# A change to a kernel

A Trainium2 kernel in Tile. Each change is traced through the code before it is run; then its result is given, and at the end why.

## The inputs

From the reference program:

~~~python
D_MODEL = 1024
BATCH = 1
SEQ = 512
DEPTH = 1
D_MIX = D_MODEL
D_LRU = D_MIX // 2
LRU_BLOCKS = 8
LRU_BLOCK = D_LRU // LRU_BLOCKS
CONV_WIDTH = 4
LRU_C = 8.0
N_HEADS = 8
N_KV_HEADS = 2
GQA_GROUP = N_HEADS // N_KV_HEADS
HEAD_DIM = (D_MIX - D_LRU) // N_HEADS
D_ATTN = N_HEADS * HEAD_DIM
WINDOW = 128
BLOCK_Q = 128
D_FF = 2816
RMS_EPS = 1e-6
D_IN = 2 * D_LRU + (N_HEADS + 2 * N_KV_HEADS) * HEAD_DIM
MASK_VALUE = -1e30
kernel_name = "hybrid_rglru_swa_sink_macaron"
_drawn_inputs = setup_inputs
def setup_inputs(seed: int = 0) -> dict:
    key = jax.random.key(seed)
    ks = jax.random.split(key, 32)
    f32 = jnp.float32
    def nrm(k, shape, scale):
        return jax.random.normal(k, shape, f32) * scale
    def gain(k, n):
        return 1.0 + 0.05 * jax.random.normal(k, (DEPTH, n), f32)
    u = jax.random.uniform(ks[13], (DEPTH, D_LRU), f32, 0.9, 0.999)
    return {
        "x": jax.random.normal(ks[0], (BATCH, SEQ, D_MODEL), f32),
        "ffn1_pre_g": gain(ks[1], D_MODEL),
        "ffn1_w_gu": nrm(ks[2], (DEPTH, D_MODEL, 2 * D_FF), D_MODEL ** -0.5),
        "ffn1_w_down": nrm(ks[3], (DEPTH, D_FF, D_MODEL), D_FF ** -0.5),
        "ffn1_post_g": gain(ks[4], D_MODEL),
        "mix_pre_g": gain(ks[5], D_MODEL),
        "w_in": nrm(ks[6], (DEPTH, D_MODEL, D_IN), D_MODEL ** -0.5),
        "conv_w": nrm(ks[7], (DEPTH, CONV_WIDTH, D_LRU), CONV_WIDTH ** -0.5),
        "conv_b": nrm(ks[8], (DEPTH, D_LRU), 0.01),
        "w_rg": nrm(ks[9], (DEPTH, LRU_BLOCKS, LRU_BLOCK, LRU_BLOCK), LRU_BLOCK ** -0.5),
        "b_rg": nrm(ks[10], (DEPTH, D_LRU), 0.01),
        "w_ig": nrm(ks[11], (DEPTH, LRU_BLOCKS, LRU_BLOCK, LRU_BLOCK), LRU_BLOCK ** -0.5),
        "b_ig": nrm(ks[12], (DEPTH, D_LRU), 0.01),
        "lru_lambda": jnp.log(u) - jnp.log1p(-u),
        "sinks": nrm(ks[14], (DEPTH, N_HEADS), 1.0),
        "g_lru_out": gain(ks[15], D_LRU),
        "g_attn_out": gain(ks[16], D_ATTN),
        "w_o": nrm(ks[17], (DEPTH, D_MIX, D_MODEL), D_MIX ** -0.5),
        "mix_post_g": gain(ks[18], D_MODEL),
        "ffn2_pre_g": gain(ks[19], D_MODEL),
        "ffn2_w_gu": nrm(ks[20], (DEPTH, D_MODEL, 2 * D_FF), D_MODEL ** -0.5),
        "ffn2_w_down": nrm(ks[21], (DEPTH, D_FF, D_MODEL), D_FF ** -0.5),
        "ffn2_post_g": gain(ks[22], D_MODEL),
    }
def setup_inputs(seed=0):
    import zlib
    import numpy as np
    out = dict(_drawn_inputs(seed))
    spreads = {}
    factors = {'conv_b': 2.778, 'b_rg': 39.638, 'b_ig': 28.127, 'ffn2_post_g': 3.582}
    for name, (base, spread) in spreads.items():
        noise = np.random.default_rng([zlib.crc32(name.encode()), seed]).standard_normal(out[name].shape)
        drawn = base * np.exp(spread * noise) if base else spread * noise
        out[name] = __import__('jax').numpy.asarray(drawn.astype(out[name].dtype))
    for name, factor in factors.items():
        out[name] = (out[name] * factor).astype(out[name].dtype)
    return out
~~~

## The kernel

This version passes the check below. Parts that the changes do not touch are left out, as marked.

~~~python
from contextlib import ExitStack
import concourse.bass as bass
import concourse.tile as tile
from concourse import mybir
from concourse.masks import make_identity
from concourse._compat import with_exitstack
F32 = mybir.dt.float32
F32R = mybir.dt.float32r
U8 = mybir.dt.uint8
AF = mybir.ActivationFunctionType
ALU = mybir.AluOpType
AX = mybir.AxisListType
P = 128
T = 512
NB = T // P
D = 1024
KD = D // P
F = 2816
FC = F // P
C = 512
KC = C // P
HD = 64
# ... lines 23 to 29 stand in the diff
CLASSIC1, CLASSIC2 = 4, 6
SEVEN_DOWN1, SEVEN_DOWN2 = (4, 16), (6, 18)
PUMPS = [(2, 1)] * 8 + [(1, 1), (1, 0), (4, 0)]
FILLS = {1: 4, 2: 5, 4: 5, 5: 5, 7: 5}
WARM = 6
AHEAD = 4
LATE = 3
ROWS = [
    ("ffn1_post_g", KD), ("mix_pre_g", KD), ("mix_post_g", KD), ("ffn2_pre_g", KD),
    ("conv_w", 4 * KC), ("conv_b", KC), ("b_rg", KC), ("b_ig", KC), ("lru_lambda", KC),
    ("g_lru_out", KC), ("g_attn_out", KC),
]
class Weights:
    def __init__(self):
        self.raws, self.tiles, self.left, self.units = [], {}, [], []
        self.loaded = self.rounded = self.split = self.taken = 0
        self.ready, self.todo, self.owed = {}, [], []
    def raw(self, load):
        self.raws.append(load)
        self.left.append(0)
        return len(self.raws) - 1
    def unit(self, raw, cast, low, pre=None):
        self.units.append((raw, cast, low, pre))
        self.left[raw] += 1
    def load(self, n=1):
        for _ in range(n):
            self.load_one()
    def load_one(self):
        if self.loaded < len(self.raws):
            self.tiles[self.loaded] = self.raws[self.loaded]()
            self.loaded += 1
    def round(self):
        if self.rounded < len(self.units):
            raw, cast, _, pre = self.units[self.rounded]
            if pre:
                pre()
            self.ready[self.rounded] = cast(self.tiles[raw])
            self.rounded += 1
    def fill(self, n, early=False):
        while self.split < min(self.taken + n, len(self.units)):
            if self.rounded == self.split:
                self.round()
            raw, _, low, _ = self.units[self.split]
            low(self.tiles[raw], *self.ready[self.split])
            self.split += 1
            self.left[raw] -= 1
            if not self.left[raw]:
                if self.owed:
                    self.owed.pop(0)()
# ... lines 79 to 82 left out
    def later(self, n, fn, *args):
        self.todo.append((self.taken + n, fn, args))
    def take(self, ahead=AHEAD):
        self.fill(1 + ahead, ahead >= AHEAD)
        self.taken += 1
        todo, self.todo = self.todo, []
        for i, fn, args in todo:
            if i <= self.taken:
                fn(*args)
            else:
                self.todo.append((i, fn, args))
        return self.ready.pop(self.taken - 1)
@with_exitstack
def tile_layer(ctx: ExitStack, tc: tile.TileContext, out: bass.AP, **ins: bass.AP):
    nc = tc.nc
    pe, dve, act, pool, sync = nc.tensor, nc.vector, nc.scalar, nc.gpsimd, nc.sync
    const = ctx.enter_context(tc.tile_pool(name="const", bufs=1))
    big = ctx.enter_context(tc.tile_pool(name="big", bufs=1))
    wpool = ctx.enter_context(tc.tile_pool(name="wpool", bufs=1))
    tmp = ctx.enter_context(tc.tile_pool(name="tmp", bufs=2))
    small = ctx.enter_context(tc.tile_pool(name="small", bufs=4))
    psum = ctx.enter_context(tc.tile_pool(name="psum", bufs=8, space=bass.MemoryType.PSUM))
    hbm = ctx.enter_context(tc.tile_pool(name="hbm", bufs=1, space=bass.MemoryType.DRAM))
    E = mybir.EngineType
    ctx.enter_context(tc.manual_schedule(engines={E.PE, E.DVE, E.Activation, E.Pool, E.SP}))
    ALL = slice(0, T)
    HALF = [slice(0, T // 2), slice(T // 2, T)]
    HALF_D = [slice(0, T), slice(T, D)]
    def bank(name):
# ... lines 112 to 117 stand in the diff
    w1, w2, w_in, w_o = ins["ffn1_w_gu"], ins["ffn2_w_gu"], ins["w_in"], ins["w_o"]
    def load_raw(srcs, nk, w, name):
        raw = wpool.tile([P, nk * w], F32, tag="raw", name=f"raw_{name}", bufs=NRAW).rearrange("p (k c) -> p k c", k=nk)
        o = 0
        for src in srcs:
            n = src.shape[1]
            sync.dma_start(raw[:, :, o:o + n], src.rearrange("(k p) c -> p k c", p=P))
            o += n
        return raw
    class Deferred:
        def tensor_sub(self, *args):
            self.args = args
        def run(self):
            dve.tensor_sub(*self.args)
    class Shared:
        parts = slice(0, KD // 2), slice(KD // 2, KD)
        def tensor_sub(self, lo, x, hi):
            for eng, ks in zip((dve, pool), self.parts):
                eng.tensor_sub(lo[:, ks], x[:, ks], hi[:, ks])
    deferred, shared = Deferred(), Shared()
    def w_tiles(nk, c, name):
        return (wpool.tile([P, nk, c], F32R, tag="whi", name=f"whi_{name}", bufs=NWS),
                wpool.tile([P, nk, c], F32R, tag="wlo", name=f"wlo_{name}", bufs=NWS))
    def add_unit(r, part, nk, c, name, low=dve):
# ... lines 142 to 155 left out
    def add_cols(src, c, nk, name, r0=0, low=(dve, dve)):
        return add_pair([src[0, r0 * P:(r0 + nk) * P, c * P:(c + 2) * P]], nk, f"{name}{c}_", low)
# ... lines 158 to 163 left out
    def add_quad(w_gu, f, name):
        half = slice(0, D // 2), slice(D // 2, D)
        srcs = [[w_gu[0, ks, o + f * P:o + (f + 2) * P] for o in (0, F)] for ks in half]
        rx, ry = (W.raw(lambda i=i: load_raw(srcs[i], 4, 4 * P, f"{name}{'xy'[i]}{f}_")) for i in range(2))
        gate, up = slice(0, 2 * P), slice(2 * P, 4 * P)
        a, c, b, d = (rx, gate), (rx, up), (ry, gate), (ry, up)
        def of(block):
            return W.tiles[block[0]][:, :, block[1]]
        def unit(block, n, pre=None):
            def cast(raw):
                assert ry < W.loaded
                hi, lo = w_tiles(4, 2 * P, f"{name}{n}{f}_")
# ... lines 176 to 189 left out
    def add_octo(w_gu, f, name):
# ... lines 191 to 193 left out
        rx, ry = ([W.raw(lambda half=half, q=q: load_raw(srcs(half, q), 2, 8 * P, f"{name}{'xy'[half]}{f}{q}_")) for q in range(2)] for half in range(2))
        gate, up = slice(0, T), slice(T, 2 * T)
        def of(block):
            return W.tiles[block[0]][:, :, block[1]]
        def unit(block, n, pre=None):
            def cast(raw):
                hi, lo = w_tiles(2, T, f"{name}{n}{f}_")
# ... lines 201 to 216 left out
    def add_seven_down(wd, f, name):
        rx, ry = (W.raw(lambda i=i: load_raw([wd[0, (f + k) * P:(f + k + 2) * P, HALF_D[i]] for k in (0, 2)], 2, D, f"{name}{'yx'[i]}d{f}_")) for i in (1, 0))
        first, second = HALF_D
        b11, b21, b12, b22 = (ry, first), (ry, second), (rx, first), (rx, second)
        def of(block):
            return W.tiles[block[0]][:, :, block[1]]
        def unit(block, n, pre=None):
            def cast(raw):
                hi, lo = w_tiles(2, T, f"{name}d{n}{f}_")
# ... lines 226 to 235 left out
        unit(b11, "p", combine(dve.tensor_add, b12, b12, b22))
        unit(b12, "q")
        unit(b21, "r", combine(dve.tensor_add, b12, b12, b11))
        unit(b12, "s", combine(dve.tensor_sub, b11, b12, b22))
        unit(b22, "t", combine(dve.tensor_add, b21, b12, b21))
        unit(b21, "u")
        unit(b11, "v")
# ... lines 243 to 261 left out
    for c in (0, 2):
        for add in add_cols(w_in, c, KD, "xl", 0, (dve, shared if c else dve)):
# ... lines 264 to 273 left out
    for c in (0, 2):
        for add in add_cols(w_in, KC + c, KD, "gt"):
# ... lines 276 to 300 left out
    xn = [[t2k(f"xn{b}{hf}") for hf in range(2)] for b in range(NB)]
    rows_t = t2k("rows")
# ... lines 303 to 307 left out
    for i in range(2):
        load_x(0, i)
        for o in (0, F):
            r = first_raw[o, i] = t2k(f"first{o}{i}").rearrange("p (k c) -> p k c", k=4)
# ... lines 312 to 315 left out
    n_rows = sum(n for _, n in ROWS)
# ... lines 317 to 341 left out
    half_g = const.tile([P, KD], F32, name="half_g")
    nsink = const.tile([P, 8], F32, name="nsink")
    def colrange(name):
        lo, n = col_of[name]
# ... lines 346 to 348 left out
    def make_cols():
# ... lines 350 to 352 left out
        dve.tensor_scalar(half_g, colrange("ffn1_post_g"), 0.5, None, op0=ALU.mult)
        dve.tensor_scalar(nsink, sinks, -1.0, None, op0=ALU.mult)
    def mm3(ps, w, k, x, start, stop):
        (hi, lo), (xh, xl) = w, x
        pe.matmul(ps, hi[:, k, :], xh, start=start, stop=False)
        pe.matmul(ps, hi[:, k, :], xl, start=False, stop=False)
        pe.matmul(ps, lo[:, k, :], xh, start=False, stop=stop)
# ... lines 360 to 367 left out
    def k_high(ws, banks, xs, sl, ks):
        for k in ks:
            xh = xs[k][0][:, sl]
            for (hi, lo), ps in zip(ws, banks):
                pe.matmul(ps[:, sl], hi[:, k, :], xh, start=k == 0, stop=False)
                pe.matmul(ps[:, sl], lo[:, k, :], xh, start=False, stop=False)
    def k_low(ws, banks, xs, sl):
        n = len(xs)
        for (hi, lo), ps in zip(ws, banks):
# ... lines 377 to 404 left out
    def stream():
        xs = [wpool.tile([P, 4 * T], F32, tag="raw", name=f"xT{i}", bufs=NRAW) for i in range(2)]
# ... lines 407 to 409 left out
    def x_parts(name):
        return [(t2k(f"xh_{name}{c}", F32R), t2k(f"xl_{name}{c}", F32R)) for c in range(KD)]
# ... lines 412 to 415 left out
    class Next:
        def __init__(self, name, pre=None, gain=None, dealt=False):
# ... lines 418 to 420 left out
            self.xs = x_parts(name)
            self.acc = tmp.tile([P, T], F32, tag="acc", name=f"acc_n{name}", bufs=3)
            self.rms = [InvRms([self.acc], mean_d, h, f"n{name}{h}") for h in range(2)]
            self.R = None
        def high(self, c, h):
            x_high(self.xs[c], xT[c][:, HALF[h]], col(self.pre, c), HALF[h])
        def low(self, c, h):
            x_low(self.xs[c], xT[c][:, HALF[h]], col(self.pre, c), HALF[h])
        def sum_squares(self, h):
            sl = HALF[h]
            for c in range(KD):
                if c == 0:
                    act.activation(self.acc[:, sl], xT[c][:, sl], AF.Square)
                else:
                    sq = square(xT[c][:, sl], sl, f"n{self.name}{c}{h}")
                    (dve if h else pool).tensor_add(self.acc[:, sl], self.acc[:, sl], sq)
        def stats(self):
            for h in range(2):
                self.rms[h].stats()
        def spread(self):
            if self.R is None:
                self.R = big.tile([P, T], F32, tag="R", name=f"R_{self.name}")
                for h in range(2):
                    act.copy(self.R[:, HALF[h]], self.rms[h].spread())
# ... lines 445 to 452 stand in the diff
                dve.scalar_tensor_tensor(x.rearrange("p (b t) -> p b t", b=NB) if self.dealt else x, dealt(xT[c]), self.gain(c), dealt(self.R), op0=ALU.mult, op1=ALU.mult)
            act.copy(b11[:, l], xa[:, l])
            dve.tensor_sub(t13[:, l], xa[:, r], xa[:, l])
            dve.tensor_sub(t13[:, r], xb[:, r], xa[:, r])
            dve.tensor_sub(t24[:, l], xb[:, r], t13[:, l])
            dve.tensor_sub(t24[:, r], xb[:, l], t24[:, l])
            for h, x in zip(highs, (xb, t13, t24)):
                act.copy(h, x)
            self.made = n, xa, b11, highs, (xb, t13, t24)
        def lows(self, k):
            n, xa, b11, highs, xs = self.made
            l, r = HALF
            dve.tensor_sub(b11[:, r], xa[:, l], b11.bitcast(F32)[:, l])
            self.t["b11", k] = b11[:, l], b11[:, r]
            for s, h, x, names in zip(("b2", "t13", "t24"), highs, xs, (("b21", "b22"), ("t1", "t3"), ("t2", "t4"))):
                lo = t2k(f"{s}l_{n}", F32R)
                dve.tensor_sub(lo, x, h.bitcast(F32))
                for i, m in enumerate(names):
                    self.t[m, k] = h[:, HALF[i]], lo[:, HALF[i]]
    class Residual:
        def __init__(self, name, gain):
            self.name, self.gain, self.two = name, gain, False
            self.ys = [None] * KD
            self.acc, self.acc2 = (tmp.tile([P, T], F32, tag="acc", name=f"acc{i}_{name}", bufs=3) for i in "ab")
            self.rms = [InvRms([self.acc2], mean_d, h, f"{name}{h}") for h in range(2)]
        def chunk(self, c, ps, part=None, eng=pool, first=None):
            if part is not None:
                (dve.tensor_sub if c >= KD // 2 else dve.tensor_add)(part, ps, part)
            else:
                part = t2k(f"y_{self.name}{c}")
                dve.tensor_copy(part, ps)
            self.ys[c] = part
            self.two = self.two or eng is not pool
            acc = self.acc if eng is pool else self.acc2
            if (c == 0) if first is None else first:
                act.activation(acc, part, AF.Square)
            else:
                eng.tensor_add(acc, acc, square(part, ALL, f"{self.name}{c}"))
        def late(self, c, ps, part, h):
            sl = HALF[h]
            if part is not None:
                self.ys[c] = part
                (dve.tensor_sub if c >= KD // 2 else dve.tensor_add)(part[:, sl], ps[:, sl], part[:, sl])
            else:
                if self.ys[c] is None:
                    self.ys[c] = t2k(f"y_{self.name}{c}")
                dve.tensor_copy(self.ys[c][:, sl], ps[:, sl])
        def late_square(self, c, h):
            self.sq = square(self.ys[c][:, HALF[h]], HALF[h], f"{self.name}{c}{h}")
        def late_add(self, h, first):
            sl = HALF[h]
            if first and not self.two:
                dve.tensor_add(self.acc2[:, sl], self.acc[:, sl], self.sq)
                return
            if first:
                dve.tensor_add(self.acc2[:, sl], self.acc2[:, sl], self.acc[:, sl])
            dve.tensor_add(self.acc2[:, sl], self.acc2[:, sl], self.sq)
        def scale(self, c, h, bc):
            y = self.ys[c][:, HALF[h]]
            dve.scalar_tensor_tensor(y, y, self.gain(c), bc, op0=ALU.mult, op1=ALU.mult)
        def add(self, c, h):
            sl = HALF[h]
            (pool if c % 2 else dve).tensor_add(xT[c][:, sl], self.ys[c][:, sl], xT[c][:, sl])
    def boundary(res, late, xs, parts, nxt, name):
        for i, (c, w) in enumerate(late):
            b = product(w, xs, HALF[0], f"{name}y{c}0")
            res.late(c, b, parts and parts[c], 0)
            res.late_square(c, 0)
            res.late_add(0, i == 0)
            W.fill((2, 3, 3)[i])
        def steps(ks, h, bc):
            for k in ks:
                res.scale(k, h, bc)
            for k in ks:
                res.add(k, h)
# ... lines 528 to 530 left out
        def spread(h):
            bcs[h] = res.rms[h].spread()
# ... lines 533 to 536 left out
        hooks = [{}, {n // 2: res.rms[0].stats, n // 2 + 1: lambda: W.fill(4)}, {0: spread_a}]
        for i, (c, w) in enumerate(late):
            b = product(w, xs, HALF[1], f"{name}y{c}1", hooks[i])
            if i == LATE - 1:
                for k in (2, 3):
                    res.scale(k, 0, bcs[0])
                res.add(2, 0)
                res.add(3, 0)
                res.late_add(1, False)
            res.late(c, b, parts and parts[c], 1)
            if i == LATE - 1:
                nxt.high(2, 0)
            res.late_square(c, 1)
            if i == 0:
                res.late_add(1, True)
        res.scale(4, 0, bcs[0])
        res.late_add(1, False)
        nxt.high(3, 0)
        res.scale(5, 0, bcs[0])
        for k in (4, 5):
            res.add(k, 0)
        for k in (4, 5):
            nxt.high(k, 0)
        ws = [W.take(0) for _ in range(4)]
        banks = [bank(f"{name}n{i}") for i in range(4)]
        k_high(ws, banks, nxt.xs, HALF[0], range(0, 4))
        for k in (6, 7):
            res.scale(k, 0, bcs[0])
        for k in (6, 7):
            res.add(k, 0)
        res.rms[1].stats()
# ... lines 568 to 585 left out
    class Hidden:
# ... lines 587 to 595 left out
        def both(self, f, eng):
            eng.tensor_mul(self.u[f], self.u[f], self.g.pop(f))
        def split(self, f):
            us, n = self.u.pop(f), f"{self.name}{f}"
            hh, hl = t2k(f"hh{n}", F32R), t2k(f"hl{n}", F32R)
# ... lines 601 to 603 left out
        def high(self, name, x):
            hh = t2k(f"hh{name}", F32R)
            act.copy(hh, x)
            self.forms[name] = hh, x
        def low(self, name):
            hh, x = self.forms[name]
            hl = t2k(f"hl{name}", F32R)
# ... lines 611 to 637 left out
        def quad(self, f, last, ahead, seven_down=False, beside=lambda i: None):
            n = f"{self.name}{f}"
            l, r = HALF
            hs = None if seven_down else [(t2k(f"hh{n}{j}", F32R), t2k(f"hl{n}{j}", F32R)) for j in range(2)]
            def seven(b, form, first, ahead=AHEAD):
                hi, lo = W.take(ahead)
                for j in range(2):
                    o, js = b[:, HALF[j]], slice(j * P, (j + 1) * P)
                    for k in range(4):
                        xh, xl = self.nxt.t[form, k]
                        for i, (w, x) in enumerate(((hi, xh), (hi, xl), (lo, xh))):
                            pe.matmul(o, w[:, k, js], x, start=first and i + j + k == 0, stop=k == 3 and i == 2, skip_group_check=True)
            def low_parts(x, h):
# ... lines 651 to 653 left out
                def own(t):
                    return t.rearrange("p (t b) -> p b t", b=NB)[:, 2 * h:2 * h + 2] if self.nxt.dealt else t[:, HALF[h]]
# ... lines 656 to 662 left out
            def last_half():
                dve.tensor_mul(g1, g1, u4)
            A, D, B = (bank(f"{s}{n}") for s in "adb")
            p1, p7, u4 = (wt(f"{s}{n}") for s in ("p1", "p7", "u4"))
            u2, g1 = ((t2k if seven_down else wt)(f"{s}{n}") for s in ("u2", "g1"))
            seven(A, "b11", True)
# ... lines 669 to 673 left out
            act.copy(u2, A)
# ... lines 675 to 683 left out
            dve.tensor_add(u2, u2, D)
            dve.tensor_mul(u2, p1, u2)
            W.later(1, low_parts, u2, 0)
            beside(5)
            seven(A, "b22", False, ahead)
            act.activation(g1, A, AF.Silu)
            if last:
                last_half()
                low_parts(g1, 1)
            else:
                W.later(1, last_half)
                W.later(2, low_parts, g1, 1)
# ... lines 696 to 698 left out
        def octo(self, f, beside):
            n = f"{self.name}{f}"
            def did(i):
                for fn in beside.get(i, ()):
                    fn()
            h_hbm = hbm.tile([4 * P, T], F32, name=f"h_{n}")
            def seven(b, form, first, i):
                for q in range(2):
                    hi, lo = W.take()
                    for tb in range(2):
                        blk = slice(tb * P, (tb + 1) * P)
                        for k in range(2):
                            xh, xl = self.nxt.t[form, 2 * q + k]
                            for j, (x, w) in enumerate(((xh, hi), (xl, hi), (xh, lo))):
                                pe.matmul(b[tb], x[:, blk], w[:, k, :], start=first and q + k + j == 0, stop=q + k == 2 and j == 2, skip_group_check=True)
                    did(i + q / 2)
            def each(fn, *args):
                for xs in zip(*args):
                    fn(*xs)
            def turned(xs, h):
                for tb, x in enumerate(xs):
                    dve.transpose(z.rearrange("p (j n b) -> p b j n", n=32, b=NB)[:, 2 * h + tb], x.rearrange("p (j n) -> p j n", n=32))
                def put():
                    for i in range(4):
                        sync.dma_start(h_hbm[:, i * P:(i + 1) * P].rearrange("(j a) n -> a j n", a=32), z[32 * i:32 * (i + 1)].rearrange("p (j n) -> p j n", n=P))
                if h:
# ... lines 725 to 734 stand in the diff
            seven(A, "b11", True, 0)
            each(act.copy, B, A)
            seven(Dd, "t3", True, 1)
            each(act.copy, p7, Dd)
            seven(A, "t2", False, 2)
            each(act.copy, u2, A)
            seven(B, "b21", False, 3)
            W.later(1, each, silu, p1, B)
            seven(A, "t1", False, 4)
            each(act.copy, u4, A)
            W.later(1, each, add, u4, p7)
            seven(Dd, "t4", False, 5)
            each(add, u2, Dd)
            each(mul, u2, p1)
            W.later(1, turned, u2, 0)
            seven(A, "b22", False, 6)
            each(silu, g1, A)
            W.later(1, each, mul, g1, u4)
            W.later(1, turned, g1, 1)
            return h_hbm
# ... lines 755 to 763 stand in the diff
                self.seven_left(f, x[0, 0], 0)
            return {2: [fetch], 3.5: [begin], 4.5: [lambda: self.seven_right(f, x[0, 1], 0)], 5: [lambda: self.seven_left(f, x[1, 0], 1)],
                    5.5: [lambda: self.seven_right(f, x[1, 1], 1)], 6: [lambda: self.steps.pop(0)()]}
        def fetched(self, f, h_hbm):
            for c in range(f, f + 4):
                x = t2k(f"hx{self.name}{c}")
                sync.dma_start(x, h_hbm[(c - f) * P:(c - f + 1) * P])
                self.u[c] = x
        def classic(self, n, banks, extra, ahead=AHEAD):
            xs, nxt = self.nxt.xs, self.nxt
            extra = dict(extra)
            def beside(i):
                for fn, k in extra.get(i, ()):
                    fn(k)
            for f in range(2, n):
                pg = product(W.take(ahead), xs, name=f"pg{self.name}{f}", hooks={4: nxt.stats} if f == 2 and nxt.R is None else {})
                if f == 2:
                    nxt.spread()
                    for i in range(2):
                        self.gate(i, banks[2 * i])
                        self.up(i, banks[2 * i + 1])
                    for i in range(2):
                        self.both(i, pool)
                    beside(f)
# ... lines 788 to 800 left out
            return [self.hs.pop(f) for f in range(n)]
        def chunks(self, f0, f1, ahead=AHEAD):
            for f in range(f0, f1, 2):
                self.quad(f, f == f1 - 2, ahead if f == f1 - 2 else AHEAD)
            return [self.hs.pop(f) for f in range(f0, f1)]
        def last_chunks(self, f, h_hbm, extra):
            self.fetched(f, h_hbm)
            todo = list(range(f, f + 4))
            self.quad(f + 4, True, AHEAD, beside=lambda i: (extra.get(i, lambda: None)(), self.split(todo.pop(0)) if i > 1 else None))
            return [self.hs.pop(c) for c in range(f, f + 6)]
# ... lines 811 to 815 left out
    def seven_down(hid, f, one, part, forms=None):
        forms = forms or hid.seven_forms(f)
        A, B, Dd, E_ = ([bank(f"y{s}{hid.name}{f}{i}") for i in range(2)] for s in "abde")
        for banks, form, blocks in ((A, "a11", []), (Dd, "s3", [(1, 1)]), (B, "a12", [(0, 0)]), (A, "s2", [(1, 0)]),
# ... lines 820 to 824 left out
            if hid.steps:
                hid.steps.pop(0)()
            for i in range(2 if form != "a11" else 0):
                st = t2k("stage")
# ... lines 829 to 832 left out
    n1 = Next("a", gain=lambda c: g1[:, c:c + 1], dealt=True)
    ssx = const.tile([P, 2 * NB], F32, name="ssx")
    g1 = const.tile([P, KD], F32, name="g1")
# ... lines 836 to 849 left out
    def turned_high(h, c, tp, eng=act):
        for j in range(2):
            x, g = n1.xs[c + j], g1[:, c + j:c + j + 1]
# ... lines 853 to 856 left out
    def turned_low(h, c, tp):
        for j in range(2):
            x_low(n1.xs[c + j], tp[:, HALF[j]], g1[:, c + j:c + j + 1], HALF[h])
# ... lines 860 to 864 left out
        (hi, lo), sl = ws[j], slice(4 * i, 4 * i + 4)
        return hi[:, sl, :], lo[:, sl, :], first_raw[(0, F)[j], i]
    def first_hi(j, i):
        hi, lo, raw = piece(j, i)
        act.copy(hi, raw)
    def first_lo(j, i, eng=dve):
        hi, lo, raw = piece(j, i)
# ... lines 872 to 890 left out
    dve.tensor_copy(g1, g1_ps[:, :KD])
# ... lines 892 to 924 left out
    ws += [W.take(0) for _ in range(2)]
# ... lines 926 to 930 left out
    for b in range(NB):
# ... lines 932 to 947 left out
    n1.sums(0)
# ... lines 949 to 951 left out
    n1.sums(1)
    n1.lows(1)
    make_cols()
    def decay_factor():
        lam = colrange("lru_lambda")
        def s4(name):
            return const.tile([P, KC], F32, name=name)
# ... lines 959 to 966 left out
        dve.tensor_mul(s, s, z)
        s2 = s4("s2")
        dve.tensor_mul(s2, s, s)
        q = s4("q")
        dve.tensor_scalar(q, s2, 1.0 / 15, None, op0=ALU.mult)
        for n in (13, 11, 9, 7, 5, 3):
            dve.scalar_tensor_tensor(q, q, 1.0 / n, s2, op0=ALU.add, op1=ALU.mult)
        dve.scalar_tensor_tensor(q, q, 1.0, s, op0=ALU.add, op1=ALU.mult)
        ka = s4("ka")
        dve.tensor_scalar(ka, lam, 0.0, LRU_C, op0=ALU.min, op1=ALU.mult)
        dve.scalar_tensor_tensor(ka, q, -2.0 * LRU_C, ka, op0=ALU.mult, op1=ALU.add)
        nka = s4("nka")
        dve.tensor_scalar(nka, ka, -1.0, None, op0=ALU.mult)
        return ka, nka
    gw, home = {}, []
    v4 = lambda t: t.rearrange("p (a b) -> p a b", a=NB)
    up8 = t2k("up8", U8).rearrange("p (a b) -> p a b", a=NB)
    up8f = up8.rearrange("p a b -> p (a b)")
    def load_gates():
        for nm in ("w_rg", "w_ig"):
            t = t2k(f"bd_{nm}").rearrange("p (a b) -> p a b", a=KC)
            pool.memset(t, 0.0)
            src = ins[nm][0].rearrange("(c j) i o -> j i c o", j=2)
            for j in range(2):
# ... lines 991 to 1003 stand in the diff
        pool.affine_select(v4(upf), v4(neg), pattern=[[0, NB], [1, P]], base=0, channel_multiplier=-1, compare_op=ALU.is_gt, fill=0.0)
        pool.memset(neg, MASK_VALUE)
# ... lines 1006 to 1012 stand in the diff
    def by_channels(banks, w, h, first):
        (hi, lo), (hh, hl_) = w, h
        for m in range(4):
            o, ms = banks[m // 2][:, HALF[m % 2]], slice(m * P, (m + 1) * P)
            for k in range(2):
                js = HALF[k]
                for i, (a, x) in enumerate(((hi, hh), (hi, hl_), (lo, hh))):
                    pe.matmul(o, a[:, k, ms], x[:, js], start=first and i + k + m % 2 == 0, stop=k == 1 and i == 2, skip_group_check=True)
    def lend(tiles):
        for x, h in zip(tiles, xT_hbm):
            pool.dma_start(h, x)
    def give_back():
        tiles, xT[:] = stream()
        for x, h in zip(tiles, xT_hbm):
            pool.dma_start(x, h)
        return tiles
    parts = [None] * KD
    late, h_hbm, decay = [], {}, []
    for g, (f0, f1) in enumerate(GROUPS1):
        if g:
            h_hbm[f0] = hid.octo(f0, hid.seven_forms_of(before, h_hbm[before]) if g > 1 else {2: [lambda: decay.append(decay_factor())]})
            if g > 1:
                seven_down(hid, before, by_channels, lambda half, dh, i: in_hbm[2 * dh + i][:, half], hid.forms)
            if f1 == FC:
                W.owed = [lambda: None] * 2
            before = f0
            if f1 < FC:
                continue
            xs = hid.last_chunks(f0, h_hbm[f0], {})
            ka, nka = decay[0]
# ... lines 1043 to 1048 stand in the diff
        for c in range(KD):
            if f1 == FC and c == 0:
                load_gates()
            if f1 == FC and c == 0:
                neg = masks()
            if f1 == FC and c == 1:
                for i in range(5, KD):
                    parts[i] = t2k(f"yp_a{i}")
                    sync.dma_start(in_halves(parts[i]), in_hbm[i // 2][:, :, i % 2])
            if f1 == FC and c == 1:
                preload(AF.Sqrt)
                x_tiles[:] = give_back()
            if f1 == FC and c == 3:
                split_gates()
            if f1 == FC and c >= KD - LATE:
                late.append((c, W.take(0)))
                W.fill(3)
                continue
            if c == 0:
                two = [W.take(), W.take()]
                pair_banks = [bank(f"ya{g}{i}") for i in range(2)]
                for k, x in enumerate(xs):
                    for w, b in zip(two, pair_banks):
                        mm3(b, w, k, x, k == 0, k == len(xs) - 1)
            b = pair_banks[c] if c < 2 else product(W.take(), xs, name=f"ya{g}{c}")
            if g == 0 and c in (0, 1, 3, 4):
                (n1.sums if c in (0, 3) else n1.lows)(2 + c // 3)
            if g == 0:
                st = t2k("stage")
# ... lines 1078 to 1082 left out
            else:
                res.chunk(c, b, parts[c])
    mx = Next("mx", "mix_pre_g")
    xl_banks = boundary(res, late, xs, parts, mx, "a")
# ... lines 1087 to 1097 left out
    def conv(c0, xps):
        for j in range(2):
            ci = c0 + j
            xcs.append(t2k(f"xc{ci}"))
            act.activation(xcs[ci], xps[ci][:, 4:], AF.Identity, bias=col("conv_b", ci), scale=col("conv_w", 3 * KC + ci))
        for w in range(3):
            for j in range(2):
                ci = c0 + j
                dve.scalar_tensor_tensor(xcs[ci], xps[ci][:, 1 + w:1 + w + T], col("conv_w", w * KC + ci), xcs[ci], op0=ALU.mult, op1=ALU.add)
    def lru_gates(ci):
        pr, pi = bank(f"rg{ci}"), bank(f"ig{ci}")
        for ps, nm in ((pr, "w_rg"), (pi, "w_ig")):
            mm3(ps, gw[nm], ci, xc_parts[ci], True, True)
        r = t2k(f"r{ci}")
        act.activation(r, pr, AF.Sigmoid, bias=col("b_rg", ci))
        ig = wt(f"ig{ci}")
        act.activation(ig, pi, AF.Sigmoid, bias=col("b_ig", ci))
        u = xcs[ci]
        pool.tensor_mul(u, ig, u)
        t = t2k(f"th{ci}")
        act.activation(t, r, AF.Tanh, scale=nka[:, ci:ci + 1])
        rs_.append(r)
        us_.append(u)
        th.append(t)
    xc_parts = {}
    def split_xc(ci):
        xh, xl = wt(f"xch{ci}", T, F32R), wt(f"xcl{ci}", T, F32R)
        act.copy(xh, xcs[ci])
        pool.tensor_sub(xl, xcs[ci], xh.bitcast(F32))
        xc_parts[ci] = xh, xl
    pk = in_product("pk", {4: mx.stats}, 2)
    W.fill(3)
    mx.spread()
    R = mx.R
    xps = [conv_in(ci, b) for ci, b in enumerate(xl_banks)]
    k0, q0 = home[0][:, :P], home[0][:, T:2 * T]
    def in_parts(b, first, name, low=dve):
        x = scaled(wt(name), b)
        dve.tensor_copy(first, x[:, :P])
        xh, xl = t2k(f"{name}h", F32R), t2k(f"{name}l", F32R)
        act.copy(xh, x)
        low.tensor_sub(xl, x, xh.bitcast(F32))
        return xh, xl
    conv(0, xps)
    split_xc(0)
    kT = in_parts(pk, k0, "kT", pool)
    pv = in_product("pv")
    vT = scaled(wt("vT"), pv)
    conv(2, xps)
    qT = []
    for j in range(4):
        b = in_product(f"pq{j}")
        if j < KC - 1:
            split_xc(j + 1)
        lru_gates(j)
        qT.append(in_parts(b, q0[:, j * P:(j + 1) * P], f"qT{j}", deferred if j == 3 else dve))
        if j == 0:
            vt = bank("vt")
            for b in range(NB):
                pe.transpose(vt[:, b * P:(b + 1) * P], vT[:, b * P:(b + 1) * P], ident)
            v = t2k("v")
            dve.tensor_copy(v, vt)
    preload(AF.Exp)
    GC, GA = 0.7978845608028654, 0.044715
    Gs = {}
    todo = []
    def later(i, fn, *args):
        todo.append((i, fn, args))
    def run_due(i):
        nonlocal todo
        due, todo = [t for t in todo if t[0] <= i], [t for t in todo if t[0] > i]
        for _, fn, args in due:
            fn(*args)
    gts, gqs = {}, {}
    def gelu_a(ci, b):
        gts[ci] = scaled(wt(f"gt{ci}"), b)
        gqs[ci] = square(gts[ci], ALL, f"g{ci}", (GC * GA) ** 0.5)
    def gelu_b(ci):
        dve.scalar_tensor_tensor(gqs[ci], gqs[ci], GC, gts[ci], op0=ALU.add, op1=ALU.mult)
    def gelu_c(ci):
        act.activation(gqs[ci], gqs[ci], AF.Tanh)
    def gelu_d(ci):
        G = t2k(f"G{ci}")
        dve.scalar_tensor_tensor(G, gqs[ci], 1.0, gts[ci], op0=ALU.add, op1=ALU.mult)
        Gs[ci] = G
    def fill_steps():
        for ci in range(KC):
            w = W.take(2)
# ... lines 1186 to 1190 left out
            if ci < KC - 1:
# ... lines 1192 to 1198 left out
    def pump(n):
        for _ in range(n):
# ... lines 1201 to 1217 left out
    ssq = const.tile([P, NB], F32, name="ssq")
# ... lines 1219 to 1239 left out
    def scores(b, n):
# ... lines 1241 to 1256 left out
        nm = small.tile([P, 4], F32, tag="nm", name=f"nm{b}{n}")
        dve.scalar_tensor_tensor(nm, mx_, -scale, nsink[:, 4 * n:4 * n + 4], op0=ALU.mult, op1=ALU.min)
        es = small.tile([P, 4], F32, tag="es", name=f"es{b}{n}")
        dve.tensor_add(es, nm, sinks[:, 4 * n:4 * n + 4])
        unit[b, n] = heads, nm, es
    def exps(b, n):
        heads, nm, es = unit[b, n]
        dsum = small.tile([P, 4], F32, tag="dsum", name=f"dsum{b}{n}")
        sc = wt(f"sc{b}{n}")
        for j in range(4):
            hs = slice(j * P, (j + 1) * P)
            act.activation(sc[:, hs], heads[j], AF.Exp, bias=nm[:, j:j + 1], scale=scale, accum_out=dsum[:, j:j + 1])
# ... lines 1269 to 1273 left out
    def turn_p(b, n):
# ... lines 1275 to 1282 left out
        if b > 0:
            pp = wt(f"pp{b}{n}")
            pool.affine_select(v4(pp), v4(pa), pattern=[[0, NB], [-1, P]], base=0, channel_multiplier=1, compare_op=ALU.is_gt, fill=0.0)
        pool.affine_select(v4(pa), v4(pa), pattern=[[0, NB], [1, P]], base=0, channel_multiplier=-1, compare_op=ALU.is_ge, fill=0.0)
        unit[b, n] = pa, pp
    def values(b, n):
# ... lines 1289 to 1302 left out
        yn = t2k(f"yn{b}")
        h8 = lambda t: t.rearrange("p (h d) -> p h d", h=8)
        dve.tensor_mul(h8(yn), h8(po), rden.unsqueeze(2).to_broadcast([P, 8, HD]))
        yns.append(yn)
        sum_of = lambda: act.activation(wt(f"junk{b}"), yn, AF.Square, accum_out=ssq[:, b:b + 1])
        if b < NB - 1:
# ... lines 1309 to 1311 left out
    rat = const.tile([P, NB], F32, name="rat")
    def root_rms(bs):
        act.activation(rat[:, bs], ssq[:, bs], AF.Sqrt, bias=eps, scale=1.0 / C)
    def invert_rms(bs):
        dve.reciprocal(rat[:, bs], rat[:, bs])
        for b in range(NB)[bs]:
# ... lines 1318 to 1321 left out
    units = [(b, n) for b in range(NB) for n in range(2)]
    for ci in range(KC):
# ... lines 1324 to 1326 left out
    for now in range(n_units + 2):
# ... lines 1328 to 1343 left out
        if now == 5:
            for ci in range(KC):
                root(ci)
            preload(AF.Exp)
        if now == 6:
            for ci in range(KC):
                root_u(ci)
            for ci in (2, 3):
                scan(ci)
        if now == n_units:
            scan(0)
            deferred.run()
            preload(AF.Sqrt)
            root_rms(slice(0, NB - 1))
    root_rms(slice(NB - 1, NB))
    invert_rms(slice(0, NB - 1))
    invert_rms(slice(NB - 1, NB))
    pump(100)
    ysp = [None] * KD
    scan(1)
    run_due(n_units + 1)
    gelu_b(KC - 2)
    gts[KC - 1] = scaled(wt(f"gt{KC - 1}"), gts[KC - 1])
    tps = [bank(f"atp{ci}") for ci in range(KC)]
    for ci, tp in enumerate(tps):
        for b in range(NB):
            pe.transpose(tp[:, b * P:(b + 1) * P], yns[b][:, ci * P:(ci + 1) * P], ident)
        ysp[ci + KC] = t2k(f"yah{ci}", F32R), t2k(f"yal{ci}", F32R)
        x_high(ysp[ci + KC], tp, col("g_attn_out", ci), ALL)
        if ci == 2:
            gqs[KC - 1] = square(gts[KC - 1], ALL, f"g{KC - 1}", (GC * GA) ** 0.5)
            for i in (0, 1):
                x_low(ysp[i + KC], tps[i], col("g_attn_out", i), ALL)
            gelu_b(KC - 1)
            preload(AF.Exp)
    for ci in (2, 3):
        gelu_c(ci)
    for ci in (2, 3):
        x_low(ysp[ci + KC], tps[ci], col("g_attn_out", ci), ALL)
    accl = tmp.tile([P, T], F32, tag="acc", name="acc_lru", bufs=3)
    def add_square(ci):
        if ci == 0:
            act.activation(accl, hl[0], AF.Square)
        else:
            dve.tensor_add(accl, accl, square(hl[ci], ALL, f"l{ci}"))
    def gated(ci):
        dve.scalar_tensor_tensor(hl[ci], gqs[ci], 1.0, hl[ci], op0=ALU.add, op1=ALU.mult)
    for ci in (0, 2, 1, 3):
        pool.tensor_mul(hl[ci], hl[ci], Gs[ci] if ci in Gs else gts[ci])
    for ci in (2, 3):
        gated(ci)
    for ci in range(KC):
        add_square(ci)
    preload(AF.Sqrt)
    lrms = [InvRms([accl], mean_c, h, f"lru{h}", eps4) for h in range(2)]
    res = Residual("r2", lambda c: col("mix_post_g", c))
    EARLY = KD - LATE
    def wo_attn(cs):
        ks = range(KC, KD)
        for k in ks:
            for c in cs:
                for part in ws[c]:
                    pe.matmul(banks[c], part[:, k, :], ysp[k][0], start=k == KC and part is ws[c][0], stop=False)
        for c in cs:
            for k in ks:
                pe.matmul(banks[c], ws[c][0][:, k, :], ysp[k][1], start=False, stop=False)
    ws, banks = [], []
    for c in range(EARLY):
        ws.append(W.take(0))
        banks.append(bank(f"wo{c}"))
# ... lines 1414 to 1420 left out
        if c == EARLY - 2:
            bcs = [l.spread() for l in lrms]
            for ci in range(KC):
                for h in range(2):
                    dve.tensor_mul(hl[ci][:, HALF[h]], hl[ci][:, HALF[h]], bcs[h])
                y = t2k(f"ylh{ci}", F32R), t2k(f"yll{ci}", F32R)
                x_high(y, hl[ci], col("g_lru_out", ci), ALL)
                x_low(y, hl[ci], col("g_lru_out", ci), ALL)
                ysp[ci] = y
    for k in (0, 1):
        for c in range(EARLY):
            mm3(banks[c], ws[c], k, ysp[k], False, False)
    for c in range(EARLY):
        for k in (2, 3):
            mm3(banks[c], ws[c], k, ysp[k], False, k == 3)
        res.chunk(c, banks[c], None, pool if c < 3 else dve, c in (0, 3))
# ... lines 1437 to 1440 left out
    banks = boundary(res, late, ysp, None, n2, "m")
    hid = Hidden("b", n2)
    def mm3_out(ps, h, tb, w, k, cs, start, stop):
        (hh, hl_), (hi, lo) = h, w
# ... lines 1445 to 1449 left out
    def turn_back(c):
        z = t2k(f"z{c}")
# ... lines 1452 to 1455 left out
    parts = {(tb, dh): hbm.tile([P, T], F32, name=f"yp_b{tb}{dh}") for tb in range(NB) for dh in range(2)}
    def by_tokens(banks, w, h, first):
        (hi, lo), (hh, hl_) = w, h
# ... lines 1459 to 1464 left out
    for g, (f0, f1) in enumerate(GROUPS2[:-1]):
# ... lines 1466 to 1471 left out
        hs = hid.classic(f1, banks, {2.5: turns[:2], 3: turns[2:4], 3.5: [(n2.sums, 0)], 4: [(n2.lows, 0)] + turns[4:6], 4.5: [(n2.sums, 1)], 5: [(n2.lows, 1)] + turns[6:]}, AHEAD - 1)
        for dh in range(2):
            ybanks = [bank(f"yb{g}{dh}{tb}") for tb in range(NB)]
            for f in range(f0, f1):
                if f % 2 == 0:
                    w = W.take()
                for tb in range(NB):
                    mm3_out(ybanks[tb], hs[f - f0], tb, w, f % 2, ALL, f == f0, f == f1 - 1)
                if g == 0 and (dh, f) in ((0, 0), (0, 2), (1, 2), (1, 4)):
                    (n2.sums if f == 2 * dh else n2.lows)(2 + dh)
            for tb in range(NB):
                st = t2k("stage")
# ... lines 1484 to 1487 left out
    for tb in range(NB):
        for dh in range(2):
            parts[tb, dh] = t2k(f"yp_b{tb}{dh}")
# ... lines 1491 to 1493 left out
    for i in range(2):
        x = wpool.tile([P, 2 * D], F32, tag="raw", name=f"x_rows{i}", bufs=NRAW)
        for j in range(2):
            x_rows.append(x[:, j * D:(j + 1) * D])
            pool.dma_start(x_rows[-1], x_hbm[(2 * i + j) * P:(2 * i + j + 1) * P])
    preload(AF.Sqrt)
    grow = [t2k(f"grow{dh}") for dh in range(2)]
# ... lines 1501 to 1510 left out
    for tb in range(NB):
        end = tb == NB - 1
# ... lines 1513 to 1520 left out
        for i, f in steps:
            dh, c0, c1 = pieces[i]
            mm3_out(banks[i][:, :c1 - c0], hs[f - f0], tb, weights(f, dh), f % 2, slice(c0, c1), f == f0, f == f1 - 1)
            if f == f1 - 1:
# ... lines 1525 to 1529 left out
                if end:
                    last.append(wt(f"last{i}")[:, :c1 - c0])
# ... lines 1532 to 1567 left out
~~~

## The check

Each version is built for the chip and then run in the instruction-level simulator with its race detector on. The run must end, and the outputs must be finite and agree with the reference within bounds. A version can fail by a data race, a semaphore race, a deadlock, NaN or inf, wrong values, a read of memory that it has not written, or a refusal by the build. The simulator fills memory that was never written with NaN and refuses most reads of bytes that still belong to an earlier tile. Tile gives a tile its slot at its first write; tiles of one tag take their slots in the order in which the code first writes them, while other ready work may be reordered; a deadlock over slots is found when the kernel is built.

## Change 1, to the kernel above

~~~diff
--- before.py
+++ after.py
@@ -23,7 +23,7 @@
 EPS = 1e-6
 LRU_C = 8.0
 MASK_VALUE = -1e30
-NT2K = 42
+NT2K = 38
 NW = 8
 NWS = 6
 NRAW = 5
@@ -112,6 +112,12 @@
         return psum.tile([P, T], F32, tag="bank", name=name)
     def t2k(name, dt=F32):
         return big.tile([P, T], dt, tag="t2k", name=name, bufs=NT2K)
+    spare = []
+    def fours(name, dt):
+        t = big.tile([P, NB * T], dt, tag="z", name=name, bufs=2)
+        return [t[:, i * T:(i + 1) * T] for i in range(NB)]
+    def wide(name):
+        return big.tile([P, NB * T], F32, tag="z", name=name, bufs=2)
     def wt(name, w=T, dt=F32):
         return tmp.tile([P, w], dt, tag="w", name=name, bufs=NW)
     W = Weights()
@@ -445,8 +451,11 @@
         def sums(self, k):
             n = f"{self.name}{k}"
             xa, xb, t13, t24 = (wt(f"{s}_{n}") for s in ("xa", "xb", "ta", "tb"))
-            b11 = t2k(f"b11_{n}", F32R)
-            highs = [t2k(f"{s}h_{n}", F32R) for s in ("b2", "t13", "t24")]
+            some = (lambda nm, dt: spare.pop() if spare else t2k(nm, dt)) if self.name != "a" else t2k
+            if self.name != "a" and k < 2:
+                spare.extend(fours(f"sums{k}", F32R))
+            b11 = some(f"b11_{n}", F32R)
+            highs = [some(f"{s}h_{n}", F32R) for s in ("b2", "t13", "t24")]
             l, r = HALF
             dealt = (lambda t: t.rearrange("p (t b) -> p b t", b=NB)) if self.dealt else lambda t: t
             for x, c in ((xa, k), (xb, k + 4)):
@@ -725,10 +734,10 @@
                     W.later(1, put)
             def pair(make, name):
                 return [make(f"{name}{n}{tb}") for tb in range(2)]
-            z = big.tile([P, NB * T], F32, tag="z", name=f"z{n}", bufs=1)
+            z = wide(f"z{n}")
             A, Dd, B = (pair(bank, s) for s in "adb")
             p1, p7, u4 = (pair(wt, s) for s in ("p1", "p7", "u4"))
-            u2, g1 = (pair(t2k, s) for s in ("u2", "g1"))
+            u2, g1 = pair(lambda nm: tmp.tile([P, T], F32, tag="acc", name=nm, bufs=3), "u2"), pair(t2k, "g1")
             silu = lambda o, x: act.activation(o, x, AF.Silu)
             add = lambda o, x: dve.tensor_add(o, o, x)
             mul = lambda o, x: dve.tensor_mul(o, o, x)
@@ -755,9 +764,10 @@
         def seven_forms_of(self, f, h_hbm):
             x = {}
             def fetch():
+                z = wide(f"hx{self.name}{f}")
                 for s in range(2):
                     for h in range(2):
-                        x[s, h] = t2k(f"hx{self.name}{f}{s}{h}")
+                        x[s, h] = z[:, (2 * s + h) * T:(2 * s + h + 1) * T]
                         sync.dma_start(x[s, h].rearrange("p (j n) -> p j n", j=2), h_hbm[2 * s * P:2 * (s + 1) * P, HALF[h]].rearrange("(j p) n -> p j n", p=P))
             def begin():
                 self.forms, self.blocks = {}, {}
@@ -991,13 +1001,14 @@
                 sync.dma_start(t[j * HD:(j + 1) * HD, :, j * HD:(j + 1) * HD], src[j])
             gw[nm] = t
     def split_gates():
+        tiles = fours("gates", F32R)
         for nm, w in gw.items():
-            hi, lo = (t2k(f"{p}_{nm}", F32R).rearrange("p (a b) -> p a b", a=KC) for p in ("hi", "lo"))
+            hi, lo = (tiles.pop().rearrange("p (a b) -> p a b", a=KC) for _ in range(2))
             act.copy(hi, w)
             pool.tensor_sub(lo, w, hi.bitcast(F32))
             gw[nm] = hi, lo
     def masks():
-        home.append(big.tile([P, NB * T], F32, tag="z", name="home", bufs=1))
+        home.append(wide("home"))
         neg = home[0][:, 2 * T:3 * T]
         upf = wt("upf")
         pool.memset(neg, 1.0)
@@ -1006,7 +1017,6 @@
         dve.tensor_copy(up8f, upf)
         return neg
     hid = Hidden("a", n1)
-    res = Residual("r1", lambda c: half_g[:, c:c + 1])
     in_hbm = [hbm.tile([P, 2, 2, T // 2], F32, name=f"yp_a{i}") for i in range(KD // 2)]
     def in_halves(t):
         return t.rearrange("p (a b) -> p a b", a=2)
@@ -1043,6 +1053,7 @@
         else:
             xs = hid.classic(f1, banks, {})
         if f1 == FC:
+            res = Residual("r1", lambda c: half_g[:, c:c + 1])
             for c in range(5):
                 parts[c] = t2k(f"yp_a{c}")
                 sync.dma_start(in_halves(parts[c]), in_hbm[c // 2][:, :, c % 2])
~~~

### Trace

1. The hunks in order.
   - `NT2K` goes from 42 to 38 slots of tag `t2k`, 2 KiB per partition each.
   - `fours`, `wide` and `spare` are new. `z` becomes a two-slot tag of [P, 2048] fp32, 8 KiB per slot.
   - `sums`, for any name but "a" and for k 0 and 1, takes `b11` and `highs` from quarters of a `z` tile.
   - In `octo`, `z` comes from `wide`, and the `u2` pair moves from `t2k` to `tmp` tag `acc` (3 slots).
   - `fetch` puts its four `hx` blocks into one `z` tile.
   - `split_gates` takes its four gate tiles from `fours`; `home` comes from `wide`.
   - `res = Residual("r1", ...)` moves into the `f1 == FC` branch.

2. Space. Tag `t2k` loses 4 × 2048 = 8192 bytes per partition. Tag `z` gains 4 × 512 × 4 = 8192 bytes. The `acc` tag stays at three slots, so SBUF use does not grow.

3. Do the `z` tiles overlap badly? First writes run: octo 1 writes `z`; octo 2 writes `hx` in `fetch` at step 2, then its own `z` through `turned` late. The second `z` needs the first one's `put` DMAs done. Those are queued by `W.later(1, ...)` and fire within the first takes of octo 2, before `did(2)`. The previous `hx`'s readers run from the `begin`, `seven_left`, `seven_right` and `steps` entries before the next octo. At most two tiles are live, and the DMA reads of `h_hbm` remain tracked dependencies. No cycle shows here.

4. `home` and `gates`. `masks` runs at c = 0 of the last group and `split_gates` at c = 3. By then the last octo's `z` has been put and its last `hx` user, the `seven_down` call, has been issued. Two live tiles fit two slots. `tiles.pop()` hands out quarters 3, 2, 1, 0, one name to each, and `act.copy` and `pool.tensor_sub` write them before `lru_gates` reads them. Both operands of the Pool op are SBUF, so the rule that GpSimd cannot touch PSUM is respected.

5. `sums` for n2. The call with k = 0 extends `spare` by four and pops four; k = 1 does the same; k = 2 and 3 find it empty and use `t2k`. These two `z` tiles follow `home` and `gates`, whose readers lie in the mixer, ahead of FFN 2. The slices are F32R of the same width as before, and `act.copy` and, for the right half of `b11`, `dve.tensor_sub` write them. Nothing wrong follows.

6. The `acc` tag. Octo's two `u2` tiles are written by `each(act.copy, u2, A)` and last read by `turned(u2, 0)`. Its two accumulators get slots only at first write, after the octos. `res` is used by `chunk` in the last group and by `boundary`, both after the new assignment; group 0 takes the `stage` branch. No unbound name is seen.

7. Is 38 enough for `t2k` where nothing was moved out? In `last_chunks`, n1's forms hold 4 × 7 = 28 tiles and `fetched` adds 4, making 32. `b11` gives back 4 after its product, each split adds two and frees one, and further forms drain, so the count stays under 38. `boundary` for r1 holds 12 tiles of `xs`, 8 `parts`, `up8` and the first `mx` highs: also below.

8. The mixer loop `for j in range(4)` is the next place. Live `t2k` tiles just before `lru_gates(3)`:
   - `mx.xs`: 8 pairs = 16, still needed because the `gt` products are taken in `fill_steps`, after this loop.
   - `up8` 1, `kT` 2, `v` 1.
   - `qT` for j = 0..2: 6.
   - `xcs`: 4, kept as `us_`.
   - `r` 3 and `th` 3.
   
   The sum is 36. The gates now sit in `z`; in the earlier version they made it 40, within 42.

9. `lru_gates(3)` writes `r3` and `th3`, giving 38: every slot taken. Next, `in_parts(b, q0[...], "qT3", deferred)` runs `act.copy(xh, x)` into `qT3h`, the 39th tile. `x` is a `wt` tile and `first` lies in `home`, so neither changes the count. The low half is deferred and unwritten, so it adds none yet. In the earlier version the gates' four slots were free by this point, and 39 fitted in 42.

10. Could an earlier reader free a slot? `mx.xs` awaits the `gt` products. `kT`, `v` and `qT` await scores and values. `rs_`, `us_` and `th` are lists kept for the later `root`, `root_u` and `scan` steps; the lines that read `r` again are left out, but nothing printed before the copy ends its use. If `r` were dead after its Tanh, four slots would return; keeping it in `rs_` speaks against that.

11. Does the order permit a way round? `manual_schedule` names all five engines, and ScalarE's queue is strict FIFO by the Trainium skill's tensor engine page. The Exp and later activations that would retire `r` and `th` stand behind `act.copy` of `qT3h`. The `gt` path also passes through `scaled` and `square`, and through attention steps needing Exp, before all four products drain `mx.xs`. The copy waits for a slot whose release waits, directly or through those steps, on work behind it.

12. Weighing. The `z` and `acc` moves close on their order of first writes. The reduction from 42 to 38 saves nothing in the mixer after the gates are done, where the printed lines count 39 live tiles. A cycle over slots would be found at the build, before any value exists. The doubt lies in the omitted reads of `rs_` and of the first `gt` steps. The forecast is a deadlock over `t2k` slots.

Verdict before the run: it deadlocks (chance of passing: 35 in 100).

### Result

The version deadlocked.

~~~text
DeadlockException: Deadlock detected!
Tile raw_wo6__4818 (needed by I-4819, InstDMACopy from kernel.py::130) is waiting for a slot of tag 'raw' of pool 'wpool' (bufs=5); all of that tag's slots are held by raw_wo0__4207, raw_wo2__4319, raw_wo4__4487, xT0_3401, xT1_3402.
Tile qT3h_4367 (needed by I-4369, InstTensorCopy from kernel.py::1149) is waiting for a slot of tag 't2k' of pool 'big' (bufs=38); all of that tag's slots are held by kTh_4090, kTl_4091, qT0h_4195, qT0l_4196, qT1h_4259, qT1l_4260, qT2h_4314, qT2l_4315, r0_4185, r1_4249, r2_4304, r3_4357, th0_4190, th1_4254, th2_4309, th3_4362, up8_588, v_4204, xc0_4073, xc1_4075, xc2_4134, xc3_4136, xh_mx0_3504, xh_mx1_3506, xh_mx2_3508, xh_mx3_3510, xh_mx4_3512, xh_mx5_3514, xh_mx6_3516, xh_mx7_3518, xl_mx0_3505, xl_mx1_3507, xl_mx2_3509, xl_mx3_3511, xl_mx4_3513, xl_mx5_3515, xl_mx6_3517, xl_mx7_3519.
If the tiles on a line above must be live at the same time, raise bufs= for their tag or give some of them another tag.
  line 1575, in kernel: with _tile.TileContext(nc) as tc:
~~~

## Trying a fix

Steps 8 and 9 found this fault. The message's 38 holders are `mx` 16, `xc` 4, `r` 4, `th` 4, `kT` 2, `qT0` to `qT2` 6, `up8` and `v`; `qT3h` is the 39th under `NT2K = 38`. The `gates` move left later mixer demand in `t2k`, so storage already paid for must carry that demand.

~~~diff
--- before.py
+++ after.py
@@ -1116,9 +1116,10 @@
                 ci = c0 + j
                 dve.scalar_tensor_tensor(xcs[ci], xps[ci][:, 1 + w:1 + w + T], col("conv_w", w * KC + ci), xcs[ci], op0=ALU.mult, op1=ALU.add)
+    tail = fours("tail", F32R)
     def lru_gates(ci):
         pr, pi = bank(f"rg{ci}"), bank(f"ig{ci}")
         for ps, nm in ((pr, "w_rg"), (pi, "w_ig")):
             mm3(ps, gw[nm], ci, xc_parts[ci], True, True)
-        r = t2k(f"r{ci}")
+        r = tail[0].bitcast(F32) if ci == KC - 1 else t2k(f"r{ci}")
         act.activation(r, pr, AF.Sigmoid, bias=col("b_rg", ci))
         ig = wt(f"ig{ci}")
@@ -1126,5 +1127,5 @@
         u = xcs[ci]
         pool.tensor_mul(u, ig, u)
-        t = t2k(f"th{ci}")
+        t = tail[1].bitcast(F32) if ci == KC - 1 else t2k(f"th{ci}")
         act.activation(t, r, AF.Tanh, scale=nka[:, ci:ci + 1])
         rs_.append(r)
@@ -1146,5 +1147,5 @@
         x = scaled(wt(name), b)
         dve.tensor_copy(first, x[:, :P])
-        xh, xl = t2k(f"{name}h", F32R), t2k(f"{name}l", F32R)
+        xh, xl = tail[2:] if name == "qT3" else (t2k(f"{name}h", F32R), t2k(f"{name}l", F32R))
         act.copy(xh, x)
         low.tensor_sub(xl, x, xh.bitcast(F32))
@@ -1312,5 +1313,5 @@
         rden = small.tile([P, 8], F32, tag="rden", name=f"rden{b}")
         dve.reciprocal(rden, unit[b])
-        yn = t2k(f"yn{b}")
+        yn = tmp.tile([P, T], F32, tag="acc", name=f"yn{b}", bufs=3) if b < NB - 1 else t2k(f"yn{b}")
         h8 = lambda t: t.rearrange("p (h d) -> p h d", h=8)
         dve.tensor_mul(h8(yn), h8(po), rden.unsqueeze(2).to_broadcast([P, 8, HD]))
~~~

After the last gate matmuls, `tail` can take the slot of `gates`. It holds `r3`, `th3` and both `qT3` parts, leaving 36 tiles in `t2k`. Three `yn` tiles use `acc` slots idle until `accl`, covering later demand as `th` and `r` die. No tag grows, and `tail` should be free before the `sums` of FFN 2. Left-out attention tiles, or an FFN 2 peak above 38 that the first fault hid, remain the risk. Chance of passing: 66 in 100.

The patched version was refused by the build.

~~~text
DOES NOT COMPILE: [INTERNAL_ERROR] [NCC_INLA001] Unhandled exception with message: === BIR verification failed ===
Reason: Instruction output is consumed by FP32r matmult I-4465 but is not rounded to FP32r
Instruction: I-4358
Opcode: Activation
Instruction Source: (Activation: I-4358)Source Kernel "kernel:"File "kernel.py",line 1124
Output index: 0
Argument AP:
Access Pattern: [[2048,128],[1,512]]
Offset: 0
Memory Location: {tail_4003}@SB<0,98304>(128x8192)#Internal DebugInfo: <tail_4003||[128, 2048]>
[cut]
~~~

### A second try, on top of the first

The first try removed the slot deadlock, but its patch placed incompatible data together. The message names I-4358, the Activation at line 1124, writing offset 0 of `tail_4003`, 512 elements per partition in a row of 2048. That quarter is `tail[0]`, where Sigmoid writes `r3` through `bitcast(F32)`. The same location holds `qT3h` and `qT3l`, FP32r matmul operands; I-4465 is likely one of their score matmuls. The build refuses a plain F32 Activation output to the location, so the plain F32 outputs `r3` and `th3` cannot share it. Rounding `r3` would change its values. A repair must separate the formats while still relieving `t2k`: `tail` becomes F32 for `r3`, `th3`, `yn0` and `yn1`, and the `qT3` parts become separate F32R tiles in `acc`, beside `yn2`.

~~~diff
--- before.py
+++ after.py
@@ -1116,10 +1116,10 @@
                 ci = c0 + j
                 dve.scalar_tensor_tensor(xcs[ci], xps[ci][:, 1 + w:1 + w + T], col("conv_w", w * KC + ci), xcs[ci], op0=ALU.mult, op1=ALU.add)
-    tail = fours("tail", F32R)
+    tail = fours("tail", F32)
     def lru_gates(ci):
         pr, pi = bank(f"rg{ci}"), bank(f"ig{ci}")
         for ps, nm in ((pr, "w_rg"), (pi, "w_ig")):
             mm3(ps, gw[nm], ci, xc_parts[ci], True, True)
-        r = tail[0].bitcast(F32) if ci == KC - 1 else t2k(f"r{ci}")
+        r = tail[0] if ci == KC - 1 else t2k(f"r{ci}")
         act.activation(r, pr, AF.Sigmoid, bias=col("b_rg", ci))
         ig = wt(f"ig{ci}")
@@ -1127,5 +1127,5 @@
         u = xcs[ci]
         pool.tensor_mul(u, ig, u)
-        t = tail[1].bitcast(F32) if ci == KC - 1 else t2k(f"th{ci}")
+        t = tail[1] if ci == KC - 1 else t2k(f"th{ci}")
         act.activation(t, r, AF.Tanh, scale=nka[:, ci:ci + 1])
         rs_.append(r)
@@ -1147,5 +1147,5 @@
         x = scaled(wt(name), b)
         dve.tensor_copy(first, x[:, :P])
-        xh, xl = tail[2:] if name == "qT3" else (t2k(f"{name}h", F32R), t2k(f"{name}l", F32R))
+        xh, xl = (tmp.tile([P, T], F32R, tag="acc", name=f"{name}{s}", bufs=3) if name == "qT3" else t2k(f"{name}{s}", F32R) for s in "hl")
         act.copy(xh, x)
         low.tensor_sub(xl, x, xh.bitcast(F32))
@@ -1313,5 +1313,5 @@
         rden = small.tile([P, 8], F32, tag="rden", name=f"rden{b}")
         dve.reciprocal(rden, unit[b])
-        yn = tmp.tile([P, T], F32, tag="acc", name=f"yn{b}", bufs=3) if b < NB - 1 else t2k(f"yn{b}")
+        yn = tail[2 + b] if b < 2 else tmp.tile([P, T], F32, tag="acc", name=f"yn{b}", bufs=3) if b < NB - 1 else t2k(f"yn{b}")
         h8 = lambda t: t.rearrange("p (h d) -> p h d", h=8)
         dve.tensor_mul(h8(yn), h8(po), rden.unsqueeze(2).to_broadcast([P, 8, HD]))
~~~

`tail` now has only F32 writers and should have no FP32r reader, since the `yn` transposes are plain F32; the `qT3` tiles are written as F32R. The same seven tiles stay out of `t2k`, so the count that got past slot assignment is kept. `acc` holds both `qT3` parts and `yn2`, all read before `accl` needs a slot. Left-out lines that take `acc`, or another format check or numerical fault not yet reached, remain the risk. Chance of passing: 82 in 100.

The patched version passed the check.

The run confirms that the patched version, which was not run on a chip, builds and computes right values. The patch cures the slot fault for the check and keeps `NT2K = 38`. It gives up an overlap: the write of `r3` now waits until the last gate matmuls free the slot of `gates`. That `acc` stands idle until `accl` was a guess at left-out lines. No run tested the `yn` hunks alone.

## Why change 1 failed

The deciding rule comes from the check's text: a tile gets its slot at its first write, and the build stops if no slot of its tag can free. Before the change, the gate tiles were `t2k` tiles last read, in the printed lines, by matmuls issued before this copy, so their slots came back in time. The first try's refusal points to a second rule, as the message puts it for an Activation: an output that is consumed by an FP32r matmul must be rounded to FP32r. The message gives only the write to the first quarter of `tail`; that the build judges a tile as a whole, and not by the quarter that the matmul reads, is inferred.

On a chip. The build stops while the instructions are being ordered, so no program exists and nothing reaches a chip.

The trace in hindsight. The forecast was right, and steps 8 and 9 decided it.

Step 10's doubt about `r` is settled: `r0` to `r3` are all held. Step 7's "the count stays under 38" rested on left-out split lines; the patched version passes with `NT2K = 38`, so no shortage remained there. Step 11's "through attention steps needing Exp" rested on left-out lines too, and the message names the stuck tiles but not the path.

The trace did not foresee the message's `raw` line, which is likely a consequence: it is gone in the patched version, whose edits leave that tag alone.

To carry over. When a change lowers the slot count of a tag and moves some tiles out, count the live tiles at each later stage, above all where the moved tiles were already dead: the move saves nothing there. When tiles are then put together in one larger tile, check that every writer suits every reader's format.
